# A change to a kernel

A Trainium2 kernel in raw Bass. Each change is traced through the code before it is run; then its result is given, and at the end why.

## The inputs

From the reference program:

~~~python
D_MODEL = 1024
BATCH = 1
SEQ = 256
DEPTH = 2
N_MIXERS = 2
N_CONV = (DEPTH + 1) // 2
N_NSA = DEPTH // 2
CONV_WIDTH = 31
HEAD_DIM = 64
N_HEADS = D_MODEL // HEAD_DIM
N_KV = 4
GROUP = N_HEADS // N_KV
CMP_BLOCK = 32
CMP_STRIDE = 16
CMP_HIDDEN = 256
SLC_BLOCK = 64
N_SEL = 16
WINDOW = 512
Q_BLOCK = 32
ROPE_THETA = 10000.0
NSA_IN = N_HEADS * HEAD_DIM + 6 * N_KV * HEAD_DIM + 3 * N_HEADS
N_GROUPS = 4
EXPERTS_PER_GROUP = 8
N_EXPERTS = N_GROUPS * EXPERTS_PER_GROUP
EXPERT_TOPK = 2
D_EXPERT = 512
EXPERT_BLOCK = 256
PLE_DIM = 256
EPS = 1e-6
NEG = -1e30
kernel_name = "hybrid_conv_nsa_hmoe_ple"
_drawn_inputs = setup_inputs
def setup_inputs(seed: int = 0) -> dict:
    key = jax.random.key(seed)
    ks = iter(jax.random.split(key, 40))
    D, F = D_MODEL, D_EXPERT
    def nrm(shape, fan_in):
        return jax.random.normal(next(ks), shape, jnp.float32) * (fan_in ** -0.5)
    def gain(shape):
        return 1.0 + 0.02 * jax.random.normal(next(ks), shape, jnp.float32)
    def small(shape, s=0.02):
        return s * jax.random.normal(next(ks), shape, jnp.float32)
    x = jax.random.normal(next(ks), (BATCH, SEQ, D), jnp.float32)
    p = jax.random.normal(next(ks), (DEPTH, BATCH, SEQ, PLE_DIM), jnp.float32)
    offset = jax.random.randint(next(ks), (BATCH, 1), 0, 1024, dtype=jnp.int32)
    positions = (offset + jnp.arange(SEQ, dtype=jnp.int32)[None, :]).astype(jnp.int32)
    return {
        "x": x, "p": p, "positions": positions,
        "g_mix": gain((DEPTH, D)), "g_ffn": gain((DEPTH, D)), "g_ple": gain((DEPTH, D)),
        "conv_w_pw1": nrm((N_CONV, D, 2 * D), D), "conv_b_pw1": small((N_CONV, 2 * D)),
        "conv_w_dw": nrm((N_CONV, CONV_WIDTH, D), CONV_WIDTH), "conv_b_dw": small((N_CONV, D)),
        "conv_ln_g": gain((N_CONV, D)), "conv_ln_b": small((N_CONV, D)),
        "conv_w_pw2": nrm((N_CONV, D, D), D), "conv_b_pw2": small((N_CONV, D)),
        "nsa_w_in": nrm((N_NSA, D, NSA_IN), D),
        "nsa_q_norm": gain((N_NSA, HEAD_DIM)), "nsa_k_norm": gain((N_NSA, 3, HEAD_DIM)),
        "nsa_cmp_pe": small((N_NSA, 2, CMP_BLOCK, HEAD_DIM), 0.1),
        "nsa_cmp_w1": nrm((N_NSA, 2, CMP_BLOCK * HEAD_DIM, CMP_HIDDEN), CMP_BLOCK * HEAD_DIM),
        "nsa_cmp_w2": nrm((N_NSA, 2, CMP_HIDDEN, HEAD_DIM), CMP_HIDDEN),
        "nsa_w_out": nrm((N_NSA, N_HEADS * HEAD_DIM, D), N_HEADS * HEAD_DIM),
        "moe_w_rg": nrm((DEPTH, D, N_GROUPS), D), "moe_b_rg": small((DEPTH, N_GROUPS), 0.01),
        "moe_w_re": nrm((DEPTH, D, N_EXPERTS), D), "moe_b_re": small((DEPTH, N_EXPERTS), 0.01),
        "moe_w_gate": nrm((DEPTH, N_EXPERTS, D, F), D), "moe_w_up": nrm((DEPTH, N_EXPERTS, D, F), D),
        "moe_w_down": nrm((DEPTH, N_EXPERTS, F, D), F),
        "ple_w_proj": nrm((DEPTH, PLE_DIM, D), PLE_DIM), "ple_w_gate": nrm((DEPTH, D, D), D),
    }
def setup_inputs(seed=0):
    import zlib
    import numpy as np
    out = dict(_drawn_inputs(seed))
    spreads = {}
    factors = {'g_ple': 8.0, 'nsa_q_norm': 8.0, 'nsa_k_norm': 8.0, 'moe_b_rg': 2.769, 'moe_b_re': 4.107}
    for name, (base, spread) in spreads.items():
        noise = np.random.default_rng([zlib.crc32(name.encode()), seed]).standard_normal(out[name].shape)
        drawn = base * np.exp(spread * noise) if base else spread * noise
        out[name] = __import__('jax').numpy.asarray(drawn.astype(out[name].dtype))
    for name, factor in factors.items():
        out[name] = (out[name] * factor).astype(out[name].dtype)
    return out
~~~

## The kernel

This version passes the check below. Parts that the changes do not touch are left out, as marked.

~~~python
from contextlib import ExitStack
import numpy as np
import concourse.bass as bass
from concourse import mybir
ALU = mybir.AluOpType
ACT = mybir.ActivationFunctionType
F32 = mybir.dt.float32
I32 = mybir.dt.int32
AX = mybir.AxisListType
P = 128
DEPTH = 2
D = 1024
T = 256
NT = T // P
KD = D // P
# ... lines 16 to 19 left out
NG, NE, NEG_E = 4, 32, 8
F = 512
SLOTS = 32
Q4 = D // 4
# ... lines 24 to 34 left out
N_VEC, N_MISC, N_ATT = 7, 1 + 8 + 6, 8
SCALE = DH ** -0.5
ROPE_THETA = 10000.0
ACC = 0
BGU, BGX, BHT, BY = 4, 5, 6, 7
# ... lines 40 to 45 stand in the diff
          conv_ln_g, conv_ln_b, conv_w_pw2, conv_b_pw2, nsa_w_in, nsa_q_norm, nsa_k_norm,
          nsa_cmp_pe, nsa_cmp_w1, nsa_cmp_w2, nsa_w_out, moe_w_rg, moe_b_rg, moe_w_re, moe_b_re,
          moe_w_gate, moe_w_up, moe_w_down, ple_w_proj, ple_w_gate, inv_freq, out):
    with ExitStack() as ctx:
        def sb(name, shape, dt=F32):
            return ctx.enter_context(nc.sbuf_tensor(name, shape, dt))
        def sem(name):
            return ctx.enter_context(nc.semaphore(name))
        PS = ctx.enter_context(nc.psum_tensor("PS", [P, 8, 512], F32))
        ring = sb("ring", [P, 2, 12288])
        wb = sb("wb", [P, 3, 4096])
        h = sb("h", [P, NT, D])
        hn = sb("hn", [P, NT, D])
        xnT = sb("xnT", [P, KD, T])
        ppw = sb("ppw", [P, 4096])
        ident = sb("ident", [P, P])
        ones = sb("ones", [P, P])
        upper = sb("upper", [P, P])
        cmask = sb("cmask", [P, 2, P])
# ... lines 65 to 71 stand in the diff
        iot256 = sb("iot256", [P, 32])
        iote = sb("iote", [P, 32])
        diot = sb("diot", [P, 32])
        thr = sb("thr", [P, 7])
        extc = sb("extc", [P, 1])
        nhalf = sb("nhalf", [P, 1])
        colp = sb("colp", [P, 1])
        stk = sb("stk", [P, 32])
        xtot = sb("xtot", [P, 1])
        tab = sb("tab", [P, 2, NE], I32)
        A = sb("arena", [P, 4400])
# ... lines 83 to 172 left out
        wproj = ppw[:, 2048:4096].rearrange("p (c d) -> p c d", c=2)
        pin = ppw[:, 0:512].rearrange("p (t d) -> p t d", t=NT)
        pT2 = eqr
# ... lines 176 to 179 left out
        def dense(buf):
            return buf.rearrange("p (k n) -> p k n", k=KD)
        WB = [wb[:, i, :] for i in range(3)]
# ... lines 183 to 188 left out
        S = ring[:, 1, :]
# ... lines 190 to 196 left out
        OT = S[:, 0:2048].rearrange("p (k q) -> p k q", k=8)
# ... lines 198 to 203 left out
        x_in, vec_in, misc_in, emb_in = sem("x_in"), sem("vec_in"), sem("misc_in"), sem("emb_in")
# ... lines 205 to 220 left out
        vtr, vec_ok = sem("vtr"), sem("vec_ok")
        h_dve, h_act = sem("h_dve"), sem("h_act")
        ssq_ok, var_ok, rs_ok, hn_dve, hn_act, tr_ok = sem("ssq_ok"), sem("var_ok"), sem("rs_ok"), sem("hn_dve"), sem("hn_act"), sem("tr_ok")
        xt_dve, xt_act = sem("xt_dve"), sem("xt_act")
        pw1_mm, sig_ok, glu_ok, conv_ok, lnmm, ln_c, ln_sq, ln_r, silu_ok, out_mm = [
            sem(s) for s in ("pw1_mm", "sig_ok", "glu_ok", "conv_ok", "lnmm", "ln_c", "ln_sq",
                             "ln_r", "silu_ok", "out_mm")]
        ptr, pT_ok, pp_mm, pp_ok = sem("ptr"), sem("pT_ok"), sem("pp_mm"), sem("pp_ok")
        rt_mm, rt_d, rt_e, rt_c, rt_pf, rt_s, rt_row, row_dve, row_act, tab_ok = [
            sem(s) for s in ("rt_mm", "rt_d", "rt_e", "rt_c", "rt_pf", "rt_s", "rt_row", "row_dve",
                             "row_act", "tab_ok")]
        sel_ok, wT_ok, wT_free = sem("sel_ok"), sem("wT_ok"), sem("wT_free")
        ga_mm, xg_ok, xt_mm, xgT_ok = sem("ga_mm"), sem("xg_ok"), sem("xt_mm"), sem("xgT_ok")
# ... lines 234 to 236 left out
        acc_ok = sem("acc_ok")
        XN = ("x_sel", "x_ga", "x_xg", "x_xt", "x_xgT", "x_gu", "x_sil", "x_h", "x_ht", "x_hT", "x_y", "x_ysb", "x_done", "x_wT")
        X = {n: sem(n) for n in XN}
        pl_mm, pl_sig, pl_mul = sem("pl_mm"), sem("pl_sig"), sem("pl_mul")
# ... lines 241 to 257 left out
        def _(sp):
            def cols(w, n):
                return w.rearrange("(k p) n -> p k n", p=P)[:, :, 512 * n:512 * (n + 1)]
            def gate_up_load(L, e, to, g, done):
                sp.dma_start(to, (moe_w_gate, moe_w_up)[g][L, e].rearrange("(p k) f -> p (k f)", k=8)).then_inc(done, 16)
            def down_load(L, e, to, done):
                sp.dma_start(to, moe_w_down[L, e].rearrange("(p k) d -> p (k d)", k=4)).then_inc(done, 16)
# ... lines 265 to 274 left out
            def experts(L):
# ... lines 276 to 285 left out
                for n in range(2):
                    sp.dma_start(dense(WB[n]), cols(ple_w_gate[L], n)).then_inc(ple_in[n], 16)
            def embeddings(L):
                sp.dma_start(pin, p[L, 0].rearrange("(t q) d -> q t d", q=P)).then_inc(emb_in, 16)
                sp.dma_start(wproj, ple_w_proj[L].rearrange("(c p) d -> p c d", p=P)).then_inc(emb_in, 16)
            for t in range(NT):
                sp.dma_start(h[:, t, :], x[0, t * P:(t + 1) * P, :]).then_inc(x_in, 16)
            for i, (c0, c1) in enumerate(PW1_PARTS):
                for g in range(2):
                    w = conv_w_pw1[0].rearrange("(k p) n -> p k n", p=P)[:, :, D * g + P * c0:D * g + P * c1]
                    o = P * (c0 % 4)
                    sp.dma_start(dense(PW1[2 * (c0 // 4) + g])[:, :, o:o + P * (c1 - c0)], w).then_inc(pw1_in[i], 16)
            for n in range(2):
                sp.dma_start(dense(PW2[n]), cols(conv_w_pw2[0], n)).then_inc(w2_in[n], 16)
            expert(0, 0, 0)
            sp.wait_ge(pw1_mm, 4)
            sp.dma_start(bpw2, conv_b_pw2.broadcast_to([P, D])).then_inc(x_in, 16)
# ... lines 303 to 310 left out
            sp.wait_ge(out_mm, 3)
            gate_up_load(0, 1, R1[1], 1, gu_in[1])
            sp.wait_ge(out_mm, 4)
            down_load(0, 1, R1[2], dn_in[1])
            experts(0)
            sp.wait_ge(gu_mm, NE - 1)
            sp.dma_start(dense(R0[0]), cols(nsa_w_in[0], 3)).then_inc(in_in[3], 16)
            sp.wait_ge(wT_free, NE + 1)
            sp.wait_ge(xgT_ok, NE + 1)
            sp.wait_ge(wT_ok, NE + 1)
            sp.dma_start(pei[0:16, :, :], nsa_cmp_pe[0].rearrange("s (j u) e -> j s (u e)", u=2)).then_inc(att_in, 16)
            for m, v in enumerate((nsa_q_norm[0:1, :], nsa_k_norm[0, 1:2, :], nsa_k_norm[0, 2:3, :], nsa_k_norm[0, 0:1, :])):
                sp.dma_start(gn[:, m, :], v.broadcast_to([P, DH])).then_inc(att_in, 16)
            sp.dma_start(invb, inv_freq.broadcast_to([P, DH // 2])).then_inc(att_in, 16)
            for s in range(2):
                sp.dma_start(w2c[:, s, :, :], nsa_cmp_w2[0, s].rearrange("(c p) n -> p c n", p=P)).then_inc(att_in, 16)
            for n, b in ((4, R0[1]), (0, R0[2]), (2, WB[2])):
                if n == 0:
                    sp.wait_ge(y_mm, NE - 1)
                sp.dma_start(dense(b), cols(nsa_w_in[0], n)).then_inc(in_in[n], 16)
            sp.wait_ge(pl_mm, 3)
            sp.dma_start(dense(WB[0]), cols(nsa_w_in[0], 1)).then_inc(in_in[1], 16)
            sp.wait_ge(pl_mm, 4)
            sp.dma_start(WB[1].rearrange("p (j n) -> p j n", j=16),
                         nsa_cmp_w1[0, 0].rearrange("(j p) n -> p j n", p=P)).then_inc(w2_in[0], 16)
            sp.wait_ge(h_dve, H_DVE[3])
            sp.dma_start(wgate3, nsa_w_in[0].rearrange("(k p) n -> p k n", p=P)[:, :, 2560:2608]).then_inc(gate_in, 16)
            sp.wait_ge(xp_mm, 2)
            sp.dma_start(WB[2].rearrange("p (j n) -> p j n", j=16),
                         nsa_cmp_w1[0, 1].rearrange("(j p) n -> p j n", p=P)).then_inc(w2_in[1], 16)
            sp.wait_ge(q_mm, 4)
            sp.dma_start(dense(WB[0]), cols(nsa_w_out[0], 0)).then_inc(in_in[0], 16)
            sp.wait_ge(c1_mm, 1)
            sp.dma_start(dense(WB[1]), cols(nsa_w_out[0], 1)).then_inc(in_in[1], 16)
            expert(1, 0, 0)
            sp.wait_ge(c1_mm, 1)
            down_load(1, HELD + 2, WB[2], held_in)
# ... lines 348 to 350 left out
            sp.wait_ge(out_mm, 7)
            gate_up_load(1, HELD, WB[0], 0, held_in)
            sp.wait_ge(out_mm, 8)
            gate_up_load(1, 1, R1[0], 0, gu_in[1])
            gate_up_load(1, 1, R1[1], 1, gu_in[1])
            gate_up_load(1, HELD + 1, WB[1], 1, held_in)
            experts(1)
            for t in range(NT):
                sp.wait_ge(h_dve, H_DVE[6] - 2 + 2 * t)
                sp.dma_start(out[0, t * P:(t + 1) * P, :], h[:, t, :]).then_inc(out_st, 16)
            sp.wait_ge(out_st, 16 * NT)
# ... lines 362 to 377 stand in the diff
                                  start=start and k == 0, stop=(k == KD - 1))
                i.then_inc(done, 1)
            def embeddings_T(L):
                pe.wait_ge(emb_in, 32 * (L + 1))
                for c in range(2):
# ... lines 383 to 396 stand in the diff
            norm_T(0, 0)
            norm_T(0, 1)
            def tap_columns():
                pe.wait_ge(wdw_in, 16)
                for c in range(KD):
                    i = pe.transpose(PS[:, 2, c * TAPS:(c + 1) * TAPS], wdw_rows[:, c * P:(c + 1) * P],
                                     ident[0:TAPS, 0:TAPS])
                i.then_inc(vtr, 1)
# ... lines 405 to 414 left out
            def pivot_sum():
                pe.wait_ge(conv_ok, 1)
                pe.matmul(PS[:, 6, T:2 * T], ones[:, :], cT[:, 0, :], start=True, stop=True).then_inc(lnmm, 1)
            for c in range(KD):
# ... lines 419 to 422 left out
                elif c == 2:
                    pe.wait_ge(vec_ok, 2)
                for g in range(2):
                    w = dense(PW1[2 * (c // 4) + g])
                    for k in range(KD):
                        xnT_ready(0, k, 1)
                        i = pe.matmul(PS[:, c % 4, g * T:(g + 1) * T], w[:, k, (c % 4) * P:(c % 4 + 1) * P],
                                      xnT[:, k, :], start=(k == 0), stop=(k == KD - 1))
# ... lines 431 to 440 left out
            pe.matmul(PS[:, 6, 0:T], ones[:, :], lsum[:, 0, :], start=True, stop=False)
            pe.matmul(PS[:, 7, 0:T], ones[:, :], lsum[:, 1, :], start=True, stop=False)
            for c in range(KD - 2, KD):
                pe.wait_ge(conv_ok, c + 1)
                i = pe.matmul(PS[:, 6, 0:T], ones[:, :], cT[:, c, :], start=False, stop=(c == KD - 1))
            i.then_inc(lnmm, 1)
            for c in range(KD - 2, KD):
                pe.wait_ge(ln_sq, c + 1)
                i = pe.matmul(PS[:, 7, 0:T], ones[:, :], sqb[c % 2], start=False, stop=(c == KD - 1))
            i.then_inc(lnmm, 1)
            for t in range(NT):
                for n in range(2):
                    if t == 0:
                        pe.wait_ge(w2_in[n], 16)
                    if (t, n) == (1, 0):
                        embeddings_T(0)
                    if (t, n) == (1, 1):
# ... lines 458 to 463 stand in the diff
                    i.then_inc(out_mm, 1)
            def gather(lhs):
                for t in range(NT):
                    rows = hn[:, t, :].rearrange("q (p j c) -> q j p c", j=4, c=2)
                    for j in range(4):
                        i = pe.matmul(PS[32 * j:32 * j + 32, BGX, 0:Q4].rearrange("q (p c) -> q p c", c=2), lhs[:, t, :], rows[:, j],
                                      start=(t == 0), stop=(t == NT - 1))
                return i
            def xg_T():
                for c in range(2):
                    i = pe.transpose(PS[:, BGX, Q4 + P * c:Q4 + P * (c + 1)], xg[:, c::2], ident[:, :])
                return i
            def gate_up(s, xT):
                for k in range(8):
                    for j in range(4):
                        w = w_gu(s)[:, j // 2, :, :]
                        i = pe.matmul(PS[32 * j:32 * j + 32, BGU, 0:256].rearrange("q (p c) -> q p c", c=2), xT[:, k, :],
# ... lines 481 to 483 left out
            def h_T():
                pe.sem_inc(pe_step, 1)
                for c in range(2):
                    i = pe.transpose(PS[:, BHT, 64 * c:64 * (c + 1)], hh[64:128, c::2], ident[64:128, 64:128])
                return i
            def down(s):
                for q in range(4):
                    f, c = q // 2, q % 2
                    for j in range(4):
                        i = pe.matmul(PS[32 * j:32 * j + 32, BY, 0:Q4], hT[:, c, 32 * f:32 * f + 32],
                                      w_dn(s)[:, f, c, Q4 * j:Q4 * (j + 1)], start=(q == 0), stop=(q == 3))
                return i
            def scatter(w):
                for t in range(NT):
                    for j in range(4):
                        i = pe.matmul(PS[:, ACC + j, 256 * t:256 * (t + 1)], w[32 * j:32 * j + 32, t * P:(t + 1) * P],
                                      ysb[32 * j:32 * j + 32, :], start=False, stop=False, skip_group_check=True)
# ... lines 501 to 524 stand in the diff
                    pe.matmul(PS[:, 6, 32 * t:32 * t + 32], ones[0:1, :], iote[0:1, :], start=True, stop=False)
                    if t == 1:
                        pe.matmul(PS[:, 6, 32:64], ones[:, :], Cc[:, 0, :], start=False, stop=False)
                    i = pe.matmul(PS[:, 6, 32 * t:32 * t + 32], upper[:, :], Cc[:, t, :], start=False, stop=True)
                i.then_inc(rt_pf, 1)
                for t in range(NT):
                    i = pe.matmul(PS[0:32, 4, 256:257], Cc[:, t, :], ones[:, 0:1], start=(t == 0), stop=(t == NT - 1))
                i.then_inc(rt_pf, 1)
                def rows(v, bk):
                    for t in range(NT):
                        for s in range(2):
                            i = pe.matmul(PS[:, bk, (2 * s + t) * P:(2 * s + t + 1) * P],
# ... lines 537 to 553 stand in the diff
                    ld = it * 16 + 16 * (NE // 2 * L + 1)
                    e = it * 2 + s
                    pe.wait_ge(tab_ok, L + 1)
                    more = pe.value_load(tab[0:1, 0, bass.ds(e, 1)], min_val=0, max_val=7)
                    before = pe.value_load(tab[0:1, 1, bass.ds(e, 1)], min_val=0, max_val=64)
                    with pe.If(more > 0):
# ... lines 560 to 562 left out
                        pe.wait_ge(acc_ok, 4 * (L + 1))
                        pe.sem_inc(pe_step, 1)
                        with pe.Fori(0, more) as r:
# ... lines 566 to 569 left out
                            xg_T().then_inc(X["x_xt"], 1)
# ... lines 571 to 584 left out
                    pe.wait_ge(sel_ok, it * 2 + (s + (NE + 2) * L + 2))
# ... lines 586 to 593 left out
                    pe.wait_ge(xg_ok, gi)
                    xg_T().then_inc(xt_mm, 1)
                    pe.wait_ge(wT_ok, gi - 1)
                    pe.wait_ge(y_ok, n)
                    pe.wait_ge(acc_ok, 4 * (L + 1))
                    scatter(wT[s]).then_inc(wT_free, 1)
                with pe.Fori(0, NE // 2) as it:
# ... lines 601 to 694 left out
            pe.transpose(PS[:, 0, 384:444], kcx[0:60, 2:4, :], ident[0:60, 0:60]).then_inc(kct_mm, 1)
# ... lines 696 to 749 left out
            for t in range(NT):
                for c in range(4):
                    i = pe.transpose(PS[:, 4 + c // 2, (2 * (c % 2) + t) * P:(2 * (c % 2) + t + 1) * P], Pc[:, t, 4 * c:4 * c + 4, :], ident[:, :])
# ... lines 753 to 762 left out
            for t in range(NT):
                for n in range(2):
                    pe.wait_ge(in_in[n], 32)
                    if (t, n) == (1, 0):
                        embeddings_T(1)
# ... lines 768 to 774 stand in the diff
            g = nc.gpsimd
            own = [0]
            def link(i):
                own[0] += 1
                i.then_inc(c_pool, 1)
                pool.wait_ge(c_pool, own[0])
            link(g.memset(ident[:, :], 0.0))
            link(g.affine_select(out=ident[:, :], in_=ident[:, :], compare_op=ALU.not_equal, fill=1.0, base=0,
                                 pattern=[[-1, P]], channel_multiplier=1))
            link(g.memset(ones[:, :], 1.0))
            link(g.memset(nhalf[:, :], -0.5))
            link(g.affine_select(out=upper[:, :], in_=ones[:, :], compare_op=ALU.is_gt, fill=0.0, base=0,
# ... lines 787 to 796 left out
            def rsqrt(n, x):
                pool.wait_ge(var_ok, n)
                g.tensor_tensor(x, x, nhalf[0:x.shape[0], 0:1].broadcast_to(list(x.shape)), ALU.pow).then_inc(rs_ok, 1)
# ... lines 800 to 812 left out
            def moe(L):
                g0 = (NE + 1) * L
# ... lines 815 to 818 left out
                pool.wait_ge(c_bwt, 3 * g0 + 1)
                pool.wait_ge(row_dve, L + 1)
                pool.wait_ge(row_act, L + 1)
                build_wT(curc, wT[0], c_bwt, 3 * g0 + 1, wT_ok)
                with pool.Fori(0, NE // 2) as it:
                    for s in range(2):
# ... lines 825 to 829 left out
                        with pool.If(more > 0):
                            pool.wait_ge(c_bsel, it * 4 + (2 * s + (2 * NE + 1) * L + 1))
# ... lines 832 to 848 left out
                        pool.wait_ge(c_bsel, it * 4 + (2 * s + (2 * NE + 1) * L + 2))
                        pool.sem_inc(pool_step, 1)
                        build_sel(cur32, sel[s], c_bsel, it * 4 + (2 * s + (2 * NE + 1) * L + 2), sel_ok)
                        pool.wait_ge(wT_free, it * 2 + (s + NE * L + 1))
# ... lines 853 to 865 left out
            pool.wait_ge(vec_ok, 1)
# ... lines 867 to 875 left out
            for c in range(KD):
# ... lines 877 to 879 left out
                g.tensor_tensor(dgb[c % 2], stk[:, :].unsqueeze(1).unsqueeze(1).broadcast_to(shape),
                                wst[:, :, c, :].unsqueeze(3).broadcast_to(shape), ALU.mult).then_inc(dg_ok, 1)
                if c >= 4:
                    layer_sums(c - 3)
                if c == 6:
                    pool.wait_ge(x_in, 16 * (NT + 1))
                    pool.wait_ge(hn_dve, 1)
                    pool.wait_ge(hn_act, 1)
# ... lines 888 to 890 left out
            rsqrt(3, rstd[:, 1, 0:1])
            rsqrt(4, rstd[:, 1, 1:2])
            moe(0)
            rsqrt(5, rstd[:, 1, 0:1])
            rsqrt(6, rstd[:, 1, 1:2])
            rsqrt(7, rstd[:, 1, 0:1])
            rsqrt(8, rstd[:, 1, 1:2])
            pool.wait_ge(h_dve, H_DVE[3])
# ... lines 899 to 911 left out
            rsqrt(10, rstd[:, 1, 0:1])
            rsqrt(11, rstd[:, 1, 1:2])
            moe(1)
            rsqrt(12, rstd[:, 1, 0:1])
            rsqrt(13, rstd[:, 1, 1:2])
        @block.scalar
        def _(act):
            own = [0]
            def link(i):
# ... lines 921 to 927 stand in the diff
                    act.wait_ge(h_dve, H_DVE[a])
# ... lines 929 to 934 stand in the diff
                act.wait_ge(tr_ok, 4 * a + 2 * t + 2)
                for k in range(4, KD):
                    i = nc.scalar.activation(xnT[:, k, t * P:(t + 1) * P], PS[:, 5 + 2 * t, (k - 4) * P:(k - 3) * P], ACT.Copy,
# ... lines 938 to 946 stand in the diff
                act.dma_start(dst, src, allow_slow_non_contiguous=True).then_inc(misc_in, 16)
# ... lines 948 to 955 stand in the diff
                for g in range(NKV):
                    fill2(posi[NC_ * g:NC_ * (g + 1), 2:3],
                          positions[0:1, CMP_BLOCK - 1:T:CMP_STRIDE].rearrange("o q -> q o"))
            def squares(c):
# ... lines 960 to 966 left out
            for r, v in ((ROW_MIX, g_mix), (ROW_FFN, g_ffn), (ROW_PLE, g_ple), (ROW_BPW1, conv_b_pw1),
# ... lines 968 to 971 left out
            fill2(g8[:, :, :], g_ffn.rearrange("l (p k) -> p l k", k=8))
            norm(0, ROW_MIX)
            for c in range(KD):
# ... lines 975 to 977 left out
                nc.scalar.activation(sgm[c % 2], PS[:, c % 4, T:2 * T], ACT.Sigmoid,
                                     bias=vecT[:, ROW_BPW1 + 8 + c:ROW_BPW1 + 9 + c]).then_inc(sig_ok, 1)
                if c == 0:
                    act.wait_ge(vec_ok, 2)
                    for j in range(STACK):
                        for q in range(4):
                            i = nc.scalar.copy(wst[32 * j:32 * j + 32, q, :, :],
# ... lines 985 to 991 left out
                for j in range(STACK):
                    for q in range(4):
                        i = nc.scalar.copy(xst[c % 2][32 * j:32 * j + 32, q, :],
# ... lines 995 to 1002 left out
            for t in range(NT):
                for c in range(KD):
                    act.wait_ge(ln_r, KD * t + c + 1)
                    q = slice(t * P, (t + 1) * P)
                    nc.scalar.activation(xnT[:, c, q], cT[:, c, q], ACT.Silu, scale=vecT[:, ROW_LNG + c:ROW_LNG + c + 1],
                                         bias=vecT[:, ROW_LNB + c:ROW_LNB + c + 1]).then_inc(silu_ok, 1)
            router_loads(1)
            position_loads()
            def moe(L):
                a = 3 * L + 1
                act.wait_ge(ptr, L + 1)
                nc.scalar.copy(pT2, PS[:, 4, :].rearrange("p (c q) -> p c q", c=2)).then_inc(pT_ok, 1)
                def products(n):
                    for t in range(NT):
# ... lines 1017 to 1039 stand in the diff
                        gi = it * 2 + (s + g0 + 2)
                        e = it * 2 + s
                        act.wait_ge(tab_ok, L + 1)
                        more = act.value_load(tab[0:1, 0, bass.ds(e, 1)], min_val=0, max_val=7)
                        before = act.value_load(tab[0:1, 1, bass.ds(e, 1)], min_val=0, max_val=64)
                        with act.If(more > 0):
                            with act.Fori(0, more) as r:
                                c = before + r + 1
                                act.wait_ge(X["x_ga"], c)
                                nc.scalar.copy(xg, PS[:, BGX, 0:Q4]).then_inc(X["x_xg"], 1)
                                act.wait_ge(X["x_gu"], c)
                                nc.scalar.activation(gs[64:128, :], PS[0:64, BGU, 0:256], ACT.Silu).then_inc(X["x_sil"], 1)
                                act.wait_ge(X["x_y"], c)
                                nc.scalar.copy(ysb, PS[:, BY, 0:Q4]).then_inc(X["x_ysb"], 1)
                        act.wait_ge(gu_mm, n)
                        nc.scalar.activation(gs[64:128, :], PS[0:64, BGU, 0:256], ACT.Silu).then_inc(sil_ok, 1)
                        act.wait_ge(ga_mm, gi)
                        nc.scalar.copy(xg, PS[:, BGX, 0:Q4]).then_inc(xg_ok, 1)
                        act.wait_ge(y_mm, n)
                        nc.scalar.copy(ysb, PS[:, BY, 0:Q4]).then_inc(y_ok, 1)
                act.wait_ge(wT_free, NE * (L + 1) + 1)
# ... lines 1061 to 1067 stand in the diff
                    act.wait_ge(trig_ok, 2)
                    nc.scalar.activation(tcc[0:60, 0:64], tcc[0:60, 0:64], ACT.Sin).then_inc(sin_ok, 1)
# ... lines 1070 to 1080 stand in the diff
                    nc.scalar.copy(vv[:, t, s, :], PS[:, 2 + 2 * s + t, 256:512]).then_inc(kv_act, 1)
                    if (t, s) == (0, 0):
                        xnT_copy(3, ROW_MIX + 8, 1)
            act.wait_ge(gate_mm, 1)
            nc.scalar.activation(gt, PS[:, 6, 0:128].rearrange("p (t c) -> p t c", t=2)[:, :, 0:48], ACT.Sigmoid).then_inc(gate_ok, 1)
            for u in range(2):
                act.wait_ge(xp_mm, u + 1)
                nc.scalar.copy(xp[:, :, :, u, :], PS[:, u, :].rearrange("p (s g e) -> p s g e", s=2, g=4)).then_inc(xp_ok, 1)
# ... lines 1089 to 1096 left out
            for t in range(NT):
                for n in range(2):
                    act.wait_ge(q_mm, 2 * t + n + 1)
                    nc.scalar.copy(raw[:, t, 8 * n:8 * n + 8, :],
# ... lines 1101 to 1104 left out
            def kT_copy(b, n):
                act.wait_ge(qt_mm, n)
                nc.scalar.copy(kT[:, b // 2, 2 * (b % 2):2 * (b % 2) + 2, :],
                               PS[:, 6 + b % 2, :].rearrange("p (k q) -> p k q", k=2)).then_inc(qt_act, 1)
            act.wait_ge(c1_x, 1)
            nc.scalar.activation(sq[:, 512:768], sq[:, 256:512], ACT.Sigmoid, scale=2.0 * float(np.sqrt(2.0 / np.pi))).then_inc(c1_s, 1)
            kT_copy(0, 1)
            kT_copy(1, 2)
            for b in range(4):
                act.wait_ge(qt_mm, 3 + b)
                nc.scalar.copy(qT[:, 2 * b:2 * b + 2, :], PS[:, 2 + b, :].rearrange("p (k q) -> p k q", k=2)).then_inc(qt_act, 1)
            act.wait_ge(c1_t, 1)
            nc.scalar.copy(h1T, PS[:, 1, 0:256].rearrange("p (c n) -> p c n", c=2)).then_inc(c1_T, 1)
# ... lines 1118 to 1121 left out
            for q in range(4):
                i = nc.scalar.copy(vcr[32 * q:32 * q + NC_, :, :], PS[32 * q:32 * q + NC_, 1, 256:512].rearrange("p (g e) -> p g e", g=4))
            i.then_inc(vcr_ok, 1)
            def exps(hp):
# ... lines 1126 to 1128 left out
                for i_ in range(2):
                    for t in range(NT):
                        for s in range(2):
                            n = 4 * i_ + 2 * t + s
                            v = Pb[hp % 3][:, i_, 256 * t + 128 * (t + 1) * s:256 * t + 128 * (t + 1) * (s + 1)]
                            nc.scalar.activation(v, v, ACT.Exp, scale=SCALE, bias=nmx[:, hp % 2, n:n + 1],
# ... lines 1135 to 1137 left out
            nc.scalar.activation(Pc[:, :, :, 0:NC_], Pc[:, :, :, 0:NC_], ACT.Exp, scale=SCALE).then_inc(sc_e, 1)
            exps(1)
            act.wait_ge(sct_mm, 1)
            nc.scalar.copy(PcT[:, 0:2, :], PS[:, 4, :].rearrange("p (k q) -> p k q", k=2)).then_inc(pct_ok, 1)
            def heads_out(hp):
                act.wait_ge(o_mm, hp + 1)
                nc.scalar.copy(OT[:, hp, :], PS[:, 7, 0:256]).then_inc(o_ok, 1)
            for hp in range(8):
                if hp >= 1:
                    heads_out(hp - 1)
                for b in (1, 2):
                    act.wait_ge(t_mm, 3 * hp + b + 1)
                    nc.scalar.copy(pT[:, hp % 2, 512 * b:512 * (b + 1)], PS[:, 4 + b, :]).then_inc(pt_act, 1)
# ... lines 1151 to 1155 left out
        def _(dve):
            v = nc.vector
            own = [0]
            def link(i):
                own[0] += 1
                i.then_inc(c_dve, 1)
                dve.wait_ge(c_dve, own[0])
            def bc(ap, dims):
                return ap.broadcast_to(dims)
            def square_sum(a):
                if a > 0 and H_ACT[a]:
                    dve.wait_ge(h_act, H_ACT[a])
                if a > 0:
                    dve.wait_ge(h_dve, H_DVE[a] - (2 if a in (1, 3, 4) else 0))
                link(v.tensor_tensor_reduce(hn[:, 0, :], h[:, 0, :], h[:, 0, :], 1.0, 0.0, ALU.mult, ALU.add, rstd[:, 0, 0:1]))
                mean_square(0)
            def mean_square(t):
                v.tensor_scalar(rstd[:, 1, t:t + 1], rstd[:, 0, t:t + 1], 1.0 / D, EPS, ALU.mult, ALU.add).then_inc(var_ok, 1)
            def scale_half(a):
                dve.wait_ge(rs_ok, RS_BEFORE[a] + 1)
                v.tensor_scalar(hn[:, 0, :], h[:, 0, :], rstd[:, 1, 0:1], None, ALU.mult).then_inc(hn_dve, 1)
            def xnT_copy(a, row, t):
                dve.wait_ge(tr_ok, 4 * a + 2 * t + 1)
                v.tensor_tensor(xnT[:, 0:4, t * P:(t + 1) * P], PS[:, 4 + 2 * t, :].rearrange("p (k q) -> p k q", k=4),
                                bc(vecT[:, row:row + 4].unsqueeze(2), [P, 4, P]), ALU.mult).then_inc(xt_dve, 1)
            def norm(a, row):
                square_sum(a)
# ... lines 1183 to 1192 stand in the diff
                dve.wait_ge(vtr, 2)
                v.tensor_copy(wdw, PS[:, 2, 0:8 * TAPS].rearrange("p (c w) -> p c w", c=8)).then_inc(vec_ok, 1)
                dve.wait_ge(vec_ok, 2)
            dve.wait_ge(x_in, 16 * NT)
            norm(0, ROW_MIX)
            link(v.memset(cv0[:, :, 0:TAPS - 1], 0.0))
            def glu(c):
                dve.wait_ge(sig_ok, c + 1)
                v.scalar_tensor_tensor(out=cv0[:, c, TAPS - 1:], in0=PS[:, c % 4, 0:T],
                                       scalar=vecT[:, ROW_BPW1 + c:ROW_BPW1 + c + 1], in1=sgm[c % 2],
# ... lines 1203 to 1206 left out
            for c in range(KD):
# ... lines 1208 to 1223 left out
                for w in range(DVE_TAPS):
                    o = cT[:, c, :] if w % 2 == 0 else accb
                    u = cv0[:, c, w:w + T]
                    if w == 0:
                        i = v.tensor_scalar(o, u, wdw[:, c, w:w + 1], vecT[:, ROW_BDW + c:ROW_BDW + c + 1], ALU.mult, ALU.add)
# ... lines 1229 to 1262 left out
            def add_mixer(L, t):
                for n in range(2):
                    dve.wait_ge(out_mm, 4 * L + 2 * t + n + 1)
                    hs = h[:, t, 512 * n:512 * (n + 1)]
                    v.tensor_tensor(hs, PS[:, 2 * n + t, :], hs, ALU.add).then_inc(h_dve, 1)
# ... lines 1268 to 1273 left out
            def xgT_copy(dst, L):
                gain = g8[:, L, :].rearrange("p (j c) -> p j c", c=2).unsqueeze(3)
                return v.tensor_tensor(dst.rearrange("p (j c) s -> p j c s", c=2),
                                       PS[:, BGX, Q4:Q4 + 256].rearrange("p (c j s) -> p j c s", c=2, j=4),
                                       bc(gain, [P, 4, 2, SLOTS]), ALU.mult)
            def hmul():
                return v.tensor_tensor(hh[64:128, :], PS[64:128, BGU, 0:256], gs[64:128, :], ALU.mult)
            def hT_copy():
                return v.tensor_copy(hT, PS[:, BHT, 0:128].rearrange("p (c s) -> p c s", c=2))
            def moe(L):
# ... lines 1284 to 1289 left out
                square_sum(a)
                scale_half(a)
                xnT_copy(a, ROW_FFN + 8 * L, 0)
                add_mixer(L, 1)
                dve.wait_ge(ssq_ok, a + 1)
                mean_square(1)
                xnT_copy(a, ROW_FFN + 8 * L, 1)
# ... lines 1297 to 1302 stand in the diff
                for t in range(NT):
                    grp = [P, NG, NEG_E]
                    link(v.tensor_tensor(lm[:, t, :].rearrange("p (g e) -> p g e", g=NG), le[:, t, :].rearrange("p (g e) -> p g e", g=NG),
                                         bc(cg[:, t, :].unsqueeze(2), grp), ALU.add))
                v.tensor_tensor(dg, lg, bc(sm[:, 0, :].unsqueeze(2), [P, 2, NG]), ALU.subtract).then_inc(rt_d, 1)
                first_of(lm, sm[:, 2, :], O12[:, 0], sm[:, 5, :], NE)
                link(v.scalar_tensor_tensor(out=lm, in0=O12[:, 0], scalar=NEG, in1=lm, op0=ALU.mult, op1=ALU.add))
                first_of(lm, sm[:, 6, :], O12[:, 1], sm[:, 7, :], NE)
# ... lines 1311 to 1339 left out
                g0 = (NE + 1) * L
                dve.wait_ge(misc_in, 16 * N_MISC)
# ... lines 1342 to 1351 left out
                dve.wait_ge(xt_mm, g0 + 1)
# ... lines 1353 to 1356 left out
                def expert_steps(it, s):
                    n = it * 2 + (s + NE * L + 1)
                    gi = it * 2 + (s + g0 + 2)
# ... lines 1360 to 1375 left out
                    dve.wait_ge(xt_mm, gi)
# ... lines 1377 to 1383 left out
                dve.wait_ge(gu_mm, NE * L + HELD - 1)
                v.tensor_copy(R0[0], WB[0]).then_inc(gu_in[0], 16)
                expert_steps(m - 1, 1)
                dve.wait_ge(gu_mm, NE * L + HELD)
                v.tensor_copy(R1[1], WB[1]).then_inc(gu_in[1], 16)
                expert_steps(m, 0)
                dve.wait_ge(y_mm, NE * L + HELD + 1)
                v.tensor_copy(R0[2], WB[2]).then_inc(dn_in[0], 16)
                expert_steps(m, 1)
                with dve.Fori(m + 1, NE // 2) as it:
                    for s in range(2):
                        expert_steps(it, s)
                dve.wait_ge(wT_free, NE * (L + 1) + 1)
# ... lines 1397 to 1403 stand in the diff
                for t in range(NT):
                    for n in range(2):
                        b = 2 * t + n
                        dve.wait_ge(pl_sig, 4 * L + b + 1)
                        if b == 0:
                            dve.wait_ge(pp_ok, 4 * (L + 1))
                        gsl = hn[:, t, 512 * n:512 * (n + 1)]
# ... lines 1411 to 1413 left out
                        v.tensor_tensor(hs, hs, gsl, ALU.add).then_inc(h_dve, 1)
                        if (t, n) == (0, 1) and L == 0:
                            square_sum(3)
                            scale_half(3)
                        if (t, n) == (1, 0) and L == 0:
                            xnT_copy(3, ROW_MIX + 8, 0)
# ... lines 1420 to 1424 left out
            def trig_args():
                dve.wait_ge(misc_in, 16 * N_MISC)
# ... lines 1427 to 1460 left out
            dve.wait_ge(ssq_ok, 4)
# ... lines 1462 to 1527 left out
            dve.wait_ge(rs_ok, 9)
# ... lines 1529 to 1630 left out
~~~

## The check

Each version is built for the chip and then run in the instruction-level simulator with its race detector on. The run must end, and the outputs must be finite and agree with the reference within bounds. A version can fail by a data race, a semaphore race, a deadlock, NaN or inf, wrong values, a read of memory that it has not written, or a refusal by the build. The simulator fills memory that was never written with NaN and refuses most reads of bytes that still belong to an earlier tile.

## Change 1, to the kernel above

~~~diff
--- before.py
+++ after.py
@@ -40,6 +40,7 @@
 HELD = NE // 2
 H_DVE = [0, 4, 6, 10, 14, 16, 20]
 H_ACT = [0, 0, 2, 2, 2, 4, 4]
+HN_AT = [1, 2, None, 3, 4, None]
 RS_BEFORE = [0, 2, 4, 6, 9, 11]
 ROW_MIX, ROW_FFN, ROW_PLE, ROW_BPW1, ROW_BDW, ROW_LNG, ROW_LNB, NROWS = 0, 16, 32, 48, 64, 72, 80, 88
 def build(nc, x, p, positions, g_mix, g_ffn, g_ple, conv_w_pw1, conv_b_pw1, conv_w_dw, conv_b_dw,
@@ -65,7 +66,7 @@
         vecT = sb("vecT", [P, NROWS])
         g8 = sb("g8", [P, 2, 8])
         wr = sb("wr", [P, DEPTH, KD, NG + NE])
-        rowb = sb("rowb", [1, DEPTH * (NG + NE)])
+        rowb = sb("rowb", [P, DEPTH * (NG + NE)])
         rstd = sb("rstd", [P, 2, NT])
         iot = sb("iot", [P, 32])
         ioti = sb("ioti", [P, 32], I32)
@@ -362,16 +363,24 @@
         @block.tensor
         def _(pe):
             def norm_T(a, t):
-                pe.wait_ge(hn_act if t else hn_dve, a + 1)
+                after_moe, late_tile = a in (2, 5), a in (1, 4) and t == 1
+                if not (after_moe or late_tile):
+                    pe.wait_ge(hn_act if t else hn_dve, HN_AT[a])
                 for k in range(KD):
+                    if after_moe and k % 2 == 0:
+                        pe.wait_ge(h_act if k % 4 else h_dve, (H_ACT if k % 4 else H_DVE)[a] - 1 + k // 4)
+                    if late_tile and k % 4 == 0:
+                        pe.wait_ge(h_dve, H_DVE[a] - 1 + k // 4)
                     i = pe.transpose(PS[:, 4 + 2 * t + k // 4, (k % 4) * P:(k % 4 + 1) * P],
-                                     hn[:, t, k * P:(k + 1) * P], ident[:, :])
+                                     (h if after_moe or late_tile else hn)[:, t, k * P:(k + 1) * P], ident[:, :])
                     if k % 4 == 3:
                         i.then_inc(tr_ok, 1)
             def xnT_ready(a, k, t):
                 pe.wait_ge(xt_dve if k < 4 else xt_act, 2 * a + t + 1)
-            def tokens_out(w, bank, t, done, a=None, lhs=xnT, start=True):
+            def tokens_out(w, bank, t, done, a=None, lhs=xnT, start=True, between=None):
                 for k in range(KD):
+                    if k == 4 and between is not None:
+                        between()
                     if a is not None:
                         xnT_ready(a, k, t)
                     i = pe.matmul(PS[:, bank, :], lhs[:, k, t * P:(t + 1) * P], w[:, k, :],
@@ -383,14 +392,21 @@
                     for t in range(NT):
                         i = pe.transpose(PS[:, 4, (2 * c + t) * P:(2 * c + t + 1) * P], pin[:, t, c * P:(c + 1) * P], ident[:, :])
                 i.then_inc(ptr, 1)
-            def embedding_product(L, n, t):
-                if (n, t) == (0, 0):
-                    pe.wait_ge(pT_ok, L + 1)
-                    pe.wait_ge(h_dve, H_DVE[3 * L + 1])
-                for c in range(2):
-                    i = pe.matmul(PS[:, 2 * n + t, :], pT2[:, c, t * P:(t + 1) * P],
-                                  wproj[:, c, 512 * n:512 * (n + 1)], start=(c == 0), stop=(c == 1))
-                i.then_inc(pp_mm, 1)
+            def embedding_product(L, n, t, c):
+                i = pe.matmul(PS[:, 2 * n + t, :], pT2[:, c, t * P:(t + 1) * P],
+                              wproj[:, c, 512 * n:512 * (n + 1)], start=(c == 0), stop=(c == 1))
+                if c == 1:
+                    i.then_inc(pp_mm, 1)
+            def router_product(L, t):
+                a = 3 * L + 1
+                o = PS[:, BGU, 64 * t:64 * t + 36]
+                if t == 0:
+                    pe.matmul(o, ones[0:1, :], rowb[0:1, 36 * L:36 * (L + 1)], start=True, stop=False)
+                for k in range(KD):
+                    xnT_ready(a, k, t)
+                    i = pe.matmul(o, xnT[:, k, t * P:(t + 1) * P], wr[:, L, k, :], start=(t == 1 and k == 0), stop=(k == KD - 1))
+                if t == 1:
+                    i.then_inc(rt_mm, 1)
             pe.wait_ge(const_ok, 1)
             pe.wait_ge(vec_in, 16 * N_VEC)
             pe.transpose(PS[:, 0, 0:NROWS], prow[0:NROWS, 0:P], ident[0:NROWS, 0:NROWS]).then_inc(vtr, 1)
@@ -458,6 +474,9 @@
                         pe.wait_ge(pT_ok, 1)
                         norm_T(1, 0)
                     for k in range(KD):
+                        if (t, n, k) == (1, 1, 4):
+                            pe.wait_ge(misc_in, 16 * N_MISC)
+                            router_product(0, 0)
                         pe.wait_ge(silu_ok, KD * t + k + 1)
                         i = pe.matmul(PS[:, 2 * n + t, :], xnT[:, k, t * P:(t + 1) * P], dense(PW2[n])[:, k, :],
                                       start=(k == 0), stop=(k == KD - 1))
@@ -501,24 +520,16 @@
                 return i
             def moe(L):
                 a = 3 * L + 1
-                pe.wait_ge(misc_in, 16 * N_MISC)
-                xnT_ready(a, 4, 0)
-                xnT_ready(a, 0, 0)
-                for t in range(NT):
-                    if t == 1:
-                        embedding_product(L, 0, 0)
-                        embedding_product(L, 0, 1)
-                        norm_T(a, 1)
-                    o = PS[:, BGU, 64 * t:64 * t + 36]
-                    pe.matmul(o, ones[0:1, :], rowb[0:1, 36 * L:36 * (L + 1)], start=True, stop=False)
-                    for k in range(KD):
-                        xnT_ready(a, k, t)
-                        i = pe.matmul(o, xnT[:, k, t * P:(t + 1) * P], wr[:, L, k, :], start=False, stop=(k == KD - 1))
-                i.then_inc(rt_mm, 1)
-                embedding_product(L, 1, 0)
-                embedding_product(L, 1, 1)
-                pe.wait_ge(xt_dve, 2 * a + 2)
-                pe.wait_ge(xt_act, 2 * a + 2)
+                pe.wait_ge(pT_ok, L + 1)
+                pe.wait_ge(h_dve, H_DVE[a] - 2)
+                embedding_product(L, 0, 0, 0)
+                norm_T(a, 1)
+                embedding_product(L, 0, 0, 1)
+                router_product(L, 1)
+                for n, t in ((0, 1), (1, 0)):
+                    for c in range(2):
+                        embedding_product(L, n, t, c)
+                embedding_product(L, 1, 1, 0)
                 pe.wait_ge(const_ok, 2)
                 pe.wait_ge(rt_c, 2 * L + 1)
                 for t in range(NT):
@@ -537,17 +548,20 @@
                                           v[:, t, s:s + 1].broadcast_to([P, P]), ident[:, :], start=True, stop=True)
                     return i
                 g0 = (NE + 1) * L
+                pe.wait_ge(xt_act, 2 * a + 2)
                 pe.wait_ge(rt_s, 2 * L + 1)
                 rows(W4, 7).then_inc(rt_row, 1)
+                embedding_product(L, 1, 1, 1)
+                pe.wait_ge(hn_act, HN_AT[a])
                 pe.wait_ge(sel_ok, (NE + 2) * L + 1)
                 gather(sel[0]).then_inc(ga_mm, 1)
                 pe.wait_ge(rt_c, 2 * L + 2)
                 pe.matmul(PS[0:1, 4, 320:352], extc[0:32, :], upper[0:32, 0:32], start=True, stop=True)
                 pe.matmul(PS[0:1, 4, 384:416], extc[0:32, :], ident[0:32, 0:32], start=True, stop=True).then_inc(rt_row, 1)
+                pe.wait_ge(xg_ok, g0 + 1)
+                xg_T().then_inc(xt_mm, 1)
                 pe.wait_ge(rt_s, 2 * L + 2)
                 rows(S4, 6).then_inc(rt_row, 1)
-                pe.wait_ge(xg_ok, g0 + 1)
-                xg_T().then_inc(xt_mm, 1)
                 def one_expert(it, s):
                     n = it * 2 + (s + NE * L + 1)
                     gi = it * 2 + (s + g0 + 2)
@@ -768,7 +782,8 @@
                     if (t, n) == (1, 1):
                         pe.wait_ge(pT_ok, 2)
                         norm_T(4, 0)
-                    tokens_out(dense(WB[n]), 2 * n + t, t, out_mm, lhs=OT)
+                    tokens_out(dense(WB[n]), 2 * n + t, t, out_mm, lhs=OT,
+                               between=(lambda: router_product(1, 0)) if (t, n) == (1, 1) else None)
             moe(1)
         @block.gpsimd
         def _(pool):
@@ -921,7 +936,7 @@
                 own[0] += 1
                 i.then_inc(c_act, 1)
                 act.wait_ge(c_act, own[0])
-            def norm_half(a):
+            def square_sum(a):
                 if a == 0:
                     act.wait_ge(x_in, 16 * NT)
                 else:
@@ -929,6 +944,7 @@
                     if H_ACT[a]:
                         act.wait_ge(h_act, H_ACT[a])
                 nc.scalar.activation(hn[:, 1, :], h[:, 1, :], ACT.Square, accum_out=rstd[:, 0, 1:2]).then_inc(ssq_ok, 1)
+            def scale_half(a):
                 act.wait_ge(rs_ok, RS_BEFORE[a] + 2)
                 nc.scalar.activation(hn[:, 1, :], h[:, 1, :], ACT.Copy, scale=rstd[:, 1, 1:2]).then_inc(hn_act, 1)
             def xnT_copy(a, row, t):
@@ -938,9 +954,9 @@
                                              scale=vecT[:, row + k:row + k + 1])
                 i.then_inc(xt_act, 1)
             def norm(a, row):
-                norm_half(a)
-                if a == 0:
-                    act.wait_ge(vec_ok, 1)
+                square_sum(a)
+                scale_half(a)
+                act.wait_ge(vec_ok, 1)
                 for t in range(NT):
                     xnT_copy(a, row, t)
             def fill2(dst, src):
@@ -948,8 +964,8 @@
             def router_loads(L):
                 fill2(wr[:, L, :, 0:NG], moe_w_rg[L].rearrange("(k p) n -> p k n", p=P))
                 fill2(wr[:, L, :, NG:], moe_w_re[L].rearrange("(k p) n -> p k n", p=P))
-                fill2(rowb[0:1, 36 * L:36 * L + NG], moe_b_rg[L:L + 1, :])
-                fill2(rowb[0:1, 36 * L + NG:36 * (L + 1)], moe_b_re[L:L + 1, :])
+                fill2(rowb[:, 36 * L:36 * L + NG], moe_b_rg[L:L + 1, :].broadcast_to([P, NG]))
+                fill2(rowb[:, 36 * L + NG:36 * (L + 1)], moe_b_re[L:L + 1, :].broadcast_to([P, NE]))
             def position_loads():
                 for t in range(NT):
                     fill2(posi[:, t:t + 1], positions[0:1, t * P:(t + 1) * P].rearrange("o q -> q o"))
@@ -1017,23 +1033,24 @@
                         act.wait_ge(pp_mm, 4 * L + 2 * n + t + 1)
                         nc.scalar.copy(pp[:, t, 512 * n:512 * (n + 1)], PS[:, 2 * n + t, :]).then_inc(pp_ok, 1)
                 xnT_copy(a, ROW_FFN + 8 * L, 0)
-                norm_half(a)
+                square_sum(a)
                 xnT_copy(a, ROW_FFN + 8 * L, 1)
+                scale_half(a)
                 products(0)
                 act.wait_ge(rt_d, 2 * L + 1)
                 nc.scalar.activation(eg, dg, ACT.Exp).then_inc(rt_e, 1)
                 act.wait_ge(rt_d, 2 * L + 2)
                 nc.scalar.activation(sm[:, 4, :], sm[:, 3, :], ACT.Exp).then_inc(rt_e, 1)
                 products(1)
-                act.wait_ge(pp_ok, 4 * (L + 1))
-                for j in range(4):
-                    nc.scalar.copy(PS[:, ACC + j, :].rearrange("p (t q) -> p t q", t=2),
-                                   h[:, :, Q4 * j:Q4 * (j + 1)]).then_inc(acc_ok, 1)
                 g0 = (NE + 1) * L
                 act.wait_ge(ga_mm, g0 + 1)
                 nc.scalar.copy(xg, PS[:, BGX, 0:Q4]).then_inc(xg_ok, 1)
                 act.wait_ge(rt_row, 3 * L + 1)
                 nc.scalar.copy(wrow, PS[:, 7, :].rearrange("p (a q) -> p a q", a=2)).then_inc(row_act, 1)
+                act.wait_ge(pp_ok, 4 * (L + 1))
+                for j in range(4):
+                    nc.scalar.copy(PS[:, ACC + j, :].rearrange("p (t q) -> p t q", t=2),
+                                   h[:, :, Q4 * j:Q4 * (j + 1)]).then_inc(acc_ok, 1)
                 with act.Fori(0, NE // 2) as it:
                     for s in range(2):
                         n = it * 2 + (s + NE * L + 1)
@@ -1061,7 +1078,9 @@
                 for j in (1, 3):
                     nc.scalar.copy(h[:, :, Q4 * j:Q4 * (j + 1)],
                                    PS[:, ACC + j, :].rearrange("p (t q) -> p t q", t=2)).then_inc(h_act, 1)
-                norm(a + 1, ROW_PLE + 8 * L)
+                xnT_copy(a + 1, ROW_PLE + 8 * L, 0)
+                square_sum(a + 1)
+                xnT_copy(a + 1, ROW_PLE + 8 * L, 1)
                 if L == 0:
                     act.wait_ge(trig_ok, 1)
                     nc.scalar.activation(trig, trig, ACT.Sin).then_inc(sin_ok, 1)
@@ -1070,11 +1089,14 @@
                 for t in range(NT):
                     for n in range(2):
                         act.wait_ge(pl_mm, 4 * L + 2 * t + n + 1)
-                        nc.scalar.activation(hn[:, t, 512 * n:512 * (n + 1)], PS[:, 2 * n + t, :], ACT.Sigmoid).then_inc(pl_sig, 1)
+                        act.wait_ge(rs_ok, RS_BEFORE[a + 1] + t + 1)
+                        nc.scalar.activation(hn[:, t, 512 * n:512 * (n + 1)], PS[:, 2 * n + t, :], ACT.Sigmoid,
+                                             scale=rstd[:, 1, t:t + 1]).then_inc(pl_sig, 1)
                         if (t, n) == (1, 0) and L == 0:
                             xnT_copy(3, ROW_MIX + 8, 0)
             moe(0)
-            norm_half(3)
+            square_sum(3)
+            scale_half(3)
             for t in range(NT):
                 for s in range(2):
                     act.wait_ge(kv_dve, 2 * t + s + 1)
@@ -1183,10 +1205,9 @@
                 dve.wait_ge(ssq_ok, a + 1)
                 mean_square(1)
                 scale_half(a)
-                if a == 0:
-                    dve.wait_ge(vtr, 1)
-                    v.tensor_copy(vecT[:, :], PS[:, 0, 0:NROWS]).then_inc(vec_ok, 1)
-                    dve.wait_ge(vec_ok, 1)
+                dve.wait_ge(vtr, 1)
+                v.tensor_copy(vecT[:, :], PS[:, 0, 0:NROWS]).then_inc(vec_ok, 1)
+                dve.wait_ge(vec_ok, 1)
                 for t in range(NT):
                     xnT_copy(a, row, t)
             def tap_columns():
@@ -1297,6 +1318,9 @@
                 dve.wait_ge(const_ok, 2)
                 dve.wait_ge(rt_mm, L + 1)
                 R = PS[:, BGU, 0:128].rearrange("p (t e) -> p t e", t=2)
+                dve.wait_ge(rs_ok, RS_BEFORE[a] + 2)
+                link(v.scalar_tensor_tensor(out=R[:, 1, 0:36], in0=R[:, 1, 0:36], scalar=rstd[:, 1, 1:2], in1=rowb[:, 36 * L:36 * (L + 1)],
+                                            op0=ALU.mult, op1=ALU.add))
                 lg, le = R[:, :, 0:NG], R[:, :, NG:NG + NE]
                 first_of(lg, sm[:, 0, :], og, sm[:, 1, :], NG)
                 link(v.tensor_scalar(cg, og, -1.0, -NEG, ALU.add, ALU.mult))
@@ -1397,7 +1421,11 @@
                 for j in (0, 2):
                     v.tensor_copy(h[:, :, Q4 * j:Q4 * (j + 1)],
                                   PS[:, ACC + j, :].rearrange("p (t q) -> p t q", t=2)).then_inc(h_dve, 1)
-                norm(a + 1, ROW_PLE + 8 * L)
+                xnT_copy(a + 1, ROW_PLE + 8 * L, 0)
+                square_sum(a + 1)
+                dve.wait_ge(ssq_ok, a + 2)
+                mean_square(1)
+                xnT_copy(a + 1, ROW_PLE + 8 * L, 1)
                 if L == 0:
                     trig_args()
                     all_tables()
~~~

### Trace

1. Hunks in the diff's order.
- `HN_AT` gives `hn_dve`/`hn_act` counts per norm.
- `rowb` grows from [1,72] to [P,72], filled by broadcast.
- `norm_T` transposes `h` instead of `hn` for a=2,5, and for a=1,4 at t=1. Banks 4..7; semaphores `h_dve`, `h_act`.
- `tokens_out` gains `between`, called at k=4.
- `embedding_product` is split per c. `router_product` is new: bank BGU=4, columns 64t..64t+36.
- In the output projection, `router_product(0, 0)` is issued inside (t,n)=(1,1) at k=4. Layer 1 does the same through `between`.
- PE `moe` drops its leading waits and reorders embedding products, `xg_T` and `rows(S4, 6)`.
- ACT: `norm_half` is split, the accumulator copies move later, and the PLE sigmoid takes `scale=rstd[:, 1, t:t + 1]`.
- DVE: PLE copies come straight from transposed `h`, and router tile 1 is scaled in PSUM with `rowb` added.

2. `HN_AT`. DVE calls `scale_half` for a=0,1,3,4, giving `hn_dve` 1,2,3,4. ACT calls its own for the same a, giving `hn_act` 1..4. `[1, 2, None, 3, 4, None]` matches, and the None entries are skipped by `after_moe`.

3. `norm_T` for a=2. The waits are k=0: `h_dve` 5; k=2: `h_act` 1; k=4: `h_dve` 6; k=6: `h_act` 2. DVE copies j=0,2 (columns 0..255 and 512..767) as increments 5,6, and ACT copies j=1,3 as 1,2. Two k chunks make one j, so each chunk is covered. For a=5 the numbers are 15, 3, 16, 4, after 14 from the mixer: correct. For a=1, t=1 they are `h_dve` 3 at k=0 and 4 at k=4, matching `add_mixer(0, 1)` halves n=0,1. For a=4 they are 13 and 14.

4. `embedding_product(L, 0, 0, 0)` writes bank 0. The wait `h_dve >= H_DVE[a] - 2` is 2, so `add_mixer(L, 0)` has read banks 0 and 2. Banks 1 and 3 are written only after `norm_T(a, 1)`, which reached `h_dve` 4. That closes. The `pp_mm` order is (0,0),(0,1),(1,0),(1,1), as `products` expects.

5. `router_product(0, 0)` at (1,1), k=4. Is bank 4 free at that moment? PE order in this group is `pe.wait_ge(pT_ok, 1)`, `norm_T(1, 0)`, four projection matmuls each behind `silu_ok` 9..12, `pe.wait_ge(misc_in, 16 * N_MISC)`, then the router call.
`norm_T(1, 0)` writes `PS[:, 4 + 2 * t + k // 4, ...]`: k=0..3 fill the whole of bank 4 (512 columns), k=4..7 fill bank 5. At k=3 it raises `tr_ok` to 5.
DVE then does `dve.wait_ge(tr_ok, 4 * a + 2 * t + 1)` (5) and reads `PS[:, 4 + 2 * t, :]`, which is bank 4, columns 0..511, raising `xt_dve` to 3.
The router call begins with `if t == 0: pe.matmul(o, ones[0:1, :], rowb[0:1, ...], start=True, stop=False)`, where `o` is `PS[:, 4, 0:36]`. Only afterwards does the loop run `xnT_ready(a, k, t)`, i.e. `xt_dve >= 3`.
So the bias matmul overwrites columns 0..35 of bank 4 with no wait on the DVE read. The deleted code had `xnT_ready(a, 4, 0)` and `xnT_ready(a, 0, 0)` ahead of exactly that matmul.

6. Does some other wait order them indirectly? `silu_ok` 9..12 comes from ACT, behind `ln_r`. In ACT's program those activations precede its `moe(0)`, and DVE's `xnT_copy(a, ROW_FFN + 8 * L, 0)` sits inside DVE's `moe`, after `scale_half(a)`. The silu inputs do not depend on that copy.
`misc_in` at 240 comes from ACT's DMAs: `router_loads(1)` and `position_loads()` are issued after the silu loop and before ACT's `moe(0)`. They wait on nothing from DVE's copy either. `pT_ok` 1 was met before `norm_T` issued.
PE program order only places the bias matmul after the transposes. DVE's copy needs only the same `tr_ok` and is unordered with the matmul. This is a read against a write of the same bytes, also on the same bank and quadrants. The Trainium skill's PSUM page says such a pair on two engines collides without arbitration, and asks for a semaphore guard per bank and quadrant.

7. Layer 1. `between` calls `router_product(1, 0)` at k=4 of (1,1), after `norm_T(4, 0)`. Its first matmul again writes bank 4 with no `xt_dve >= 9`. The same hazard recurs.

8. Tile 1 router. Its first matmul has `xnT_ready(a, 0, 1)` ahead. `start` at k=0 clears bank 4's bits, but tile 0's sum is finished and its data stay, so nothing is lost. `R[:, 1, 0:36]` is one PSUM input with an SBUF scalar and an SBUF `in1`, fp32 out: legal. DVE waits `rs_ok` RS_BEFORE+2 first, and `rowb` is filled across partitions before PE passes `misc_in`, which `rt_mm` carries to DVE.

9. PLE. Sigmoid waits `rs_ok` 4+t+1 for a=2: `rsqrt(5)` and `rsqrt(6)`. `mean_square(0)` of norm 3 rewrites `rstd[:, 1, 0:1]` after DVE waited for both t=0 sigmoids. ACT's write of `hn[:, 0]` follows DVE's square dump through `link`, `var_ok` and `rs_ok`. Closed.

10. Reordering near the first gather. `hn_act` at `HN_AT[a]` guards tile 1, and tile 0 was observed in `norm_T(a, 0)`. `xg_T` waits for `xg_ok`, which ACT raises after `ga_mm` and `products(1)`. The last embedding half is issued before `gather`, so ACT can reach it. No cycle appears in the printed lines.

11. Weighing. Semaphore counts, scaling and the deadlock question close. The unguarded bias matmul into bank 4 against DVE's transpose read is met first, in layer 0's mixer output, on any schedule as far as ordering goes. Overwritten router inputs would be a later effect, possible only if the timing falls badly. The forecast is a race report on PSUM bank 4.

Verdict before the run: it fails with a data race (chance of passing: 7 in 100).

### Result

The version failed with a data race.

~~~text
PsumBankConflict: PSUM bank conflict (core 0): DVE READ(PS) and the earlier PE WRITE(PS) both use PSUM bank 4, partitions 0-31, and nothing orders them: the earlier instruction is PE instruction #329 and engine DVE is only synchronized with PE instructions through #320.
Prior Instruction I-843 :  PE Matmult wait:S[misc_in]>=240 out=[dt.float32@PS_set+2048:[[4096, 128], [1, 36]]] in=[dt.float32@rowb_set:[[72, 1], [1, 36]], dt.float32@ones_set:[[128, 1], [1, 128]]] start_tensor_calc=True stop_tensor_calc=False tile_size=(32, 128) tile_position=(0, 0) 
Current Instruction I-4663 : DVE TensorTensor wait:S[tr_ok]>=5 out=[dt.float32@xnT_set:[[2048, 128], [256, 4], [1, 128]]] in=[dt.float32@PS_set+2048:[[4096, 128], [1, 512]], dt.float32@vecT_set+16:[[88, 128], [1, 4], [0, 128]]] op=AluOpType.mult  update:S[xt_dve]++1
~~~

## Trying a fix

Steps 5 to 7 already found it. PE instruction #329, matmul I-843, waits only for misc_in>=240 and writes 36 columns of bank 4; DVE's I-4663 reads all 512 columns after tr_ok>=5. The repair must order that read before the bias matmul, in both layers: xt_dve 2a+1.

~~~diff
--- before.py
+++ after.py
@@ -402,4 +402,5 @@
                 o = PS[:, BGU, 64 * t:64 * t + 36]
                 if t == 0:
+                    xnT_ready(a, 0, 0)
                     pe.matmul(o, ones[0:1, :], rowb[0:1, 36 * L:36 * (L + 1)], start=True, stop=False)
                 for k in range(KD):
~~~

The bias matmul now follows xt_dve 3 in layer 0 and 9 in layer 1, so DVE has finished reading bank 4. The loop below asked for the same counts at once, so no new dependency cycle can arise. Bank 5's ACT read touches another bank. Tile 1's first matmul already waits. What remains is a second fault hidden by the first, in the scaled router tile, the reordered PE work or left-out lines; that seems the smaller risk. Chance of passing: 85 in 100.

The patched version passed the check.

The run confirms that the patched version ends without a race and agrees with the reference; it was not run on a chip. The patch cures the fault. Inside `router_product`, it also covers the layer 1 call. The router product stays inside the output projection; all that is given up is a bias matmul overlapping DVE's copy, and the k loop's first matmul already waited for that copy. Layer 1's share was not tested alone.

## Why change 1 failed

Two engines' accesses to one PSUM bank and quadrant need an order between them; the Trainium skill's PSUM page gives the rule. Before the change, `xnT_ready(a, 0, 0)` in `moe` supplied it ahead of the bias matmul. On a chip the harm comes whenever the two overlap: a collision error and possibly wrong data. An early write could also replace transposed values. How often they overlap was not measured.

The trace in hindsight. The forecast was right. Step 5 decided it, and step 6 ruled out `silu_ok` 9..12, `misc_in` 240 and `pT_ok` as cover; the order of `ln_r` against DVE's copy leans partly on left-out lines, and the message confirms the missing order. Steps 2 and 3 hold on a recount: HN_AT 1..4; `h_dve` 5, 6 and `h_act` 1, 2 for a=2; 15, 16 and 3, 4 for a=5. The second site, layer 1 in step 7, was not reported in the failing run; the patched version guards it by the same line. Its pass also bears out what steps 8 to 10 found on scaling and deadlock, in the simulator only.

To carry over. When a matmul group moves earlier on the TensorE queue, check that the first matmul writing the PSUM bank, a bias matmul included, is still ordered, by a wait of its own or through other waits, after the other engines' last accesses to the same bank and quadrants; a wait inside the later k loop does not cover it.
